# A change to a kernel

A Trainium2 kernel in Tile. Each change is traced through the code before it is run; then its result is given, and at the end why.

## The inputs

From the reference program:

~~~python
D_MODEL = 1024
BATCH = 1
SEQ = 128
DEPTH = 1
DEC_BATCH = 1
DEC_SEQ = 512
PAST_LEN = 128
GRID_W = 64
N_DIR = 2
D_LRU = 1024
LRU_HEADS = 16
LRU_BLOCK = D_LRU // LRU_HEADS
CONV_W = 4
LRU_C = 8.0
D_S5 = 512
S5_GROUP = 16
S5_GROUPS = D_S5 // S5_GROUP
S5_STATE = 64
D_FF = 2816
EPS = 1e-6
kernel_name = "hybrid_rglru_s5_diffusion_step"
~~~

The reference program's inputs, by name, type and shape:

~~~text
x_prompt: float32 [1, 128, 1024]
x_sample: float32 [1, 512, 1024]
c: float32 [1, 1024]
state_lru: float32 [1, 1, 2, 1024]
state_s5_re: float32 [1, 1, 2, 32, 64]
state_s5_im: float32 [1, 1, 2, 32, 64]
c_ctx: float32 [1024]
w_mod: float32 [1, 1024, 6144]
b_mod: float32 [1, 6144]
g_pre_mix: float32 [1, 1024]
g_post_mix: float32 [1, 1024]
g_pre_ffn: float32 [1, 1024]
g_post_ffn: float32 [1, 1024]
w_in: float32 [1, 1024, 2560]
conv_w: float32 [1, 4, 1024]
conv_b: float32 [1, 1024]
lru_w_r: float32 [1, 2, 16, 64, 64]
lru_b_r: float32 [1, 2, 1024]
lru_w_i: float32 [1, 2, 16, 64, 64]
lru_b_i: float32 [1, 2, 1024]
lru_lambda: float32 [1, 2, 1024]
s5_a_re: float32 [1, 2, 32, 64]
s5_a_im: float32 [1, 2, 32, 64]
s5_log_dt: float32 [1, 2, 32]
s5_b_re: float32 [1, 2, 32, 64, 16]
s5_b_im: float32 [1, 2, 32, 64, 16]
s5_c_re: float32 [1, 2, 32, 16, 64]
s5_c_im: float32 [1, 2, 32, 16, 64]
s5_d: float32 [1, 512]
s5_w_glu: float32 [1, 512, 512]
s5_b_glu: float32 [1, 512]
w_proj_lru: float32 [1, 1024, 1024]
w_proj_s5: float32 [1, 512, 1024]
w_gate: float32 [1, 1024, 2048]
b_gate: float32 [1, 2048]
w_out: float32 [1, 1024, 1024]
w_ff_in: float32 [1, 1024, 5632]
w_ff_out: float32 [1, 2816, 1024]
~~~

## The kernel

This version passes the check below. Parts that the changes do not touch are left out, as marked.

~~~python
import math
from collections import deque
from contextlib import ExitStack
import concourse.bass as bass
import concourse.tile as tile
from concourse import mybir
from concourse.masks import make_identity
from concourse._compat import with_exitstack
F32 = mybir.dt.float32
F32R = mybir.dt.float32r
AF = mybir.ActivationFunctionType
ALU = mybir.AluOpType
# ... lines 13 to 16 left out
NP = 128
NS = 512
T = NP + NS
HT = T // 2
TW = 648
TS = T + 2
# ... lines 23 to 33 left out
def hybrid_step_kernel(ctx: ExitStack, tc: tile.TileContext, A, y_prompt, y_sample, o_lru, o_re, o_im):
    nc = tc.nc
    PE, ACT, DVE, POOL, SP = nc.tensor, nc.scalar, nc.vector, nc.gpsimd, nc.sync
    ctx.enter_context(tc.manual_schedule())
    cp = ctx.enter_context(tc.tile_pool(name="const", bufs=1, side="left"))
    wp = ctx.enter_context(tc.tile_pool(name="weights", bufs=3, side="left"))
    hp = ctx.enter_context(tc.tile_pool(name="hn", bufs=2, side="left"))
    tp = ctx.enter_context(tc.tile_pool(name="tok", bufs=20, side="left"))
    psm = tc.tile_pool(name="ps", bufs=4, space=PSUM)
    ps = psm.__enter__()
    dp = ctx.enter_context(tc.tile_pool(name="dram", bufs=1, space=DRAM))
    def tt(out, a, b, op, eng=None):
        (eng or DVE).tensor_tensor(out=out, in0=a, in1=b, op=op)
    def act(out, in_, func, **kw):
        ACT.activation(out=out, in_=in_, func=func, **kw)
# ... lines 49 to 51 left out
        return ps.tile([128, 1024], F32, tag="q", name=name)
    def ttile(name, shape=(128, TW), dt=F32, pool=None):
        return (pool or tp).tile(list(shape), dt, tag="t", name=name)
# ... lines 55 to 75 left out
    POOL.memset(halfpi, math.pi / 2)
# ... lines 77 to 81 left out
    def keep_busy(n, src=None):
        q = psq("busy")
        src = ident if src is None else src
# ... lines 85 to 88 left out
    def unit(src, shape, split=True):
        units.append({"src": src, "shape": list(shape), "split": split})
        return len(units) - 1
    def fetch_to(n):
        while state["fetched"] < min(n, state["cap"]):
            u = units[state["fetched"]]
            pool, tag, bufs = u.get("rawpool", (wp, "raw", 4))
            u["raw"] = pool.tile(u["shape"], F32, tag=tag, bufs=bufs, name="raw")
            SP.dma_start(out=u["raw"], in_=u["src"])
            state["fetched"] += 1
    def split_next(eng=None, lo_eng=None, late=None):
        while state["split"] < len(units):
            i = state["split"]
            u = units[i]
            state["split"] += 1
            if not u["split"]:
                continue
            fetch_to(i + 1)
            pool, bufs = u.get("pool", (wp, 3))
            u["hi"] = pool.tile(u["shape"], F32R, tag="wh", bufs=bufs, name="wh")
            u["lo"] = pool.tile(u["shape"], F32R, tag="wl", bufs=bufs, name="wl")
            if eng is None:
                act(u["hi"], u["raw"], AF.Copy)
            else:
                eng.tensor_copy(out=u["hi"], in_=u["raw"])
            if late is None:
                tt(u["lo"], u["raw"], u["hi"], ALU.subtract, lo_eng)
            else:
                late.append(lambda: tt(u["lo"], u["raw"], u["hi"], ALU.subtract))
            fetch_to(i + 5)
            return True
        return False
    def use(i, ahead=2, eng=None):
        while True:
            done = [j for j in range(state["split"], len(units)) if units[j]["split"]]
            nxt = done[0] if done else len(units)
            n_ahead = sum(units[j]["split"] for j in range(i + 1, nxt))
            if nxt > i and (n_ahead >= ahead or not done):
                break
            split_next(eng)
        return units[i]["hi"], units[i]["lo"]
    def split_act(hi, lo, src, hi_eng="act", lo_eng=None):
        if hi_eng == "act":
            act(hi, src, AF.Copy)
        else:
            hi_eng.tensor_copy(out=hi, in_=src)
        tt(lo, src, hi, ALU.subtract, lo_eng)
    def mtile(q, w, x, ks, first=True, last=True, halves=(0, 1), ht=HT):
        n = len(ks)
        for a, k in enumerate(ks):
            wh, wl = w[a]
            xh, xl = x[k]
            for b, (ww, xx) in enumerate(((wh, xh), (wh, xl), (wl, xh))):
                for h in halves:
                    e = xx.shape[-1] if h else ht
                    mm(q[:, 512 - ht + h * ht:512 - ht + e], ww, xx[:, h * ht:e],
                       first and a == 0 and b == 0, last and a == n - 1 and b == 2)
    def wblocks(i, n=KD, c0=0, ahead=2, eng=None):
        hi, lo = use(i, ahead, eng)
        return [(hi[:, k, c0:c0 + 128], lo[:, k, c0:c0 + 128]) for k in range(n)]
    def colmajor(w, c0, n=128):
        return w[:, c0:c0 + n].rearrange("(k p) c -> p k c", p=128)
    w_in, w_gate, w_mod = A["w_in"][0], A["w_gate"][0], A["w_mod"][0]
    w_plru, w_ps5, w_out = A["w_proj_lru"][0], A["w_proj_s5"][0], A["w_out"][0]
    w_ffi, w_ffo, w_glu = A["w_ff_in"][0], A["w_ff_out"][0], A["s5_w_glu"][0]
    U_XS = [unit(colmajor(w_in, 2048 + m * 128), (128, KD, 128)) for m in range(4)]
    U_G, U_MOD = [], {1: [], 2: []}
    def mod_units(g, k):
        for a in range(2):
            c0 = g * 2048 + a * 1024
            U_MOD[g].append(unit(w_mod[k * 128:(k + 1) * 128, c0:c0 + 1024], (128, 1024), split=False))
    GO = [m for m in range(16) if m != 7] + [7]
    for m in range(15):
        U_G.append(unit(colmajor(w_gate, GO[m] * 128), (128, KD, 128)))
        if 6 <= m < 14:
            mod_units(1, m - 6)
    U_XA, U_GA = [], []
    U_GLU = None
    for c in range(0, 8, 2):
        for j in range(2):
            U_XA.append(unit(colmajor(w_in, (c + j) * 128), (128, KD, 128)))
        for j in range(2):
            U_GA.append(unit(colmajor(w_in, 1024 + (c + j) * 128), (128, KD, 128)))
            if c + j == 1:
# ... lines 173 to 186 stand in the diff
            U_PL[part, m] = unit(colmajor(w_plru, m * 128), (128, KD, 128))
        elif part == "a":
            U_PL[part, m] = unit(w_plru[0:KP * 128, m * 128:(m + 1) * 128].rearrange("(k p) c -> p k c", p=128),
                                 (128, KP, 128))
        else:
            U_PL[part, m] = unit(w_plru[KP * 128:, 0:NP1 * 128].rearrange("(k p) c -> p k c", p=128),
                                 (128, KD - KP, NP1 * 128))
    U_FI = []
    for m in range(KFF):
        U_FI.append([unit(colmajor(w_ffi, c), (128, KD, 128), split=m < 3) for c in (m * 128, DFF + m * 128)])
    U_FO = [[unit(w_ffo[b * 256:(b + 1) * 256, h * 512:(h + 1) * 512].rearrange("(k p) c -> p k c", p=128),
                  (128, 2, 512)) for b in range(KFF // 2)] for h in range(2)]
    s5p = tc.tile_pool(name="s5", bufs=1, side="right")
    s5 = s5p.__enter__()
    stp = tc.tile_pool(name="start", bufs=1, side="right")
    st = stp.__enter__()
    crow = ttile("crow")[0:16, 0:128]
    SP.dma_start(out=crow[0:8], in_=A["c_ctx"].rearrange("(k p) -> k p", p=128))
    SP.dma_start(out=crow[8:16], in_=A["c"][0].rearrange("(k p) -> k p", p=128))
    lr = st.tile([64, N5], F32, name="lr")
    li = st.tile([64, N5], F32, name="li")
    ldt = st.tile([64, 1], F32, name="ldt")
    ACT.dma_start(out=ldt, in_=A["s5_log_dt"][0].rearrange("d (g o) -> (d g) o", o=1))
    ACT.dma_start(out=lr, in_=A["s5_a_re"][0].rearrange("d g p -> (d g) p"))
    ACT.dma_start(out=li, in_=A["s5_a_im"][0].rearrange("d g p -> (d g) p"))
    def htile(name, dt, n):
        return hp.tile([128, KD * TS], dt, tag="H", name=name)[:, 0:n]
    xall = htile("xall", F32, 5 * D).rearrange("p (i c) -> p i c", i=5)
    ball = htile("ball", F32, 5 * D)
    br = ball[0:64, 0:3072].rearrange("p (a b) -> p a b", a=3)
    for i in range(5):
        SP.dma_start(out=xall[:, i], in_=A["x_prompt"][0] if i == 0 else A["x_sample"][0, (i - 1) * 128:i * 128, :])
    def b_load():
        for i, nm in enumerate(("s5_b_re", "s5_b_im", "s5_b_re")):
            ACT.dma_start(out=br[:, i, :], in_=A[nm][0].rearrange("d g p h -> (d g) (p h)"))
    rows = ttile("rows")
    vrow, h0row, srow, brow = rows[:, 0:128], rows[0:64, 128:256], rows[0:16, 256:384], rows[0:56, 384:512]
    POOL.dma_start(out=brow[0:48], in_=A["b_mod"][0].rearrange("(k p) -> k p", p=128))
    POOL.dma_start(out=brow[48:56], in_=A["g_pre_mix"][0].rearrange("(k p) -> k p", p=128))
    VOFF = {}
    off = 0
    DVE.memset(vrow, 0.0)
    for name, n in (("g_pre_ffn", 8), ("conv_w", 32), ("conv_b", 8), ("s5_d", 4),
                    ("s5_b_glu", 4), ("b_gate", 16), ("lru_b_r", 16), ("lru_b_i", 16), ("lru_lambda", 16)):
        src = A[name][0]
        if len(src.shape) == 2:
            src = src.rearrange("a (k p) -> (a k) p", p=128)
        else:
            src = src.rearrange("(k p) -> k p", p=128)
        POOL.dma_start(out=vrow[off:off + n], in_=src)
        VOFF[name] = off
        off += n
    POOL.dma_start(out=srow, in_=A["state_lru"][0, 0].rearrange("d (k p) -> (d k) p", p=128))
    POOL.dma_start(out=h0row[0:32], in_=A["state_s5_re"][0, 0].rearrange("d (g a) p -> (d g) (a p)", a=2))
    POOL.dma_start(out=h0row[32:64], in_=A["state_s5_im"][0, 0].rearrange("d (g a) p -> (d g) (a p)", a=2))
    wm, wmg = {}, []
    def wm_load(a, k, tag):
        if tag == "gp1":
            if not wmg:
                wmg.append(s5.tile([128, 4, 1024], F32, tag="gp1", name="wmg"))
            t = wmg[0][:, k % 4]
        else:
            t = wp.tile([128, 1024], F32, tag=tag, bufs=4 if tag == "raw" else 3, name="wm")
        SP.dma_start(out=t, in_=w_mod[k * 128:(k + 1) * 128, a * 1024:(a + 1) * 1024])
        wm[a, k] = t
    for k, tag in enumerate(("raw", "raw", "wh", "wl", "wh", "wl", "wh", "wl")):
        wm_load(1, k, tag)
    fetch_to(2)
    cst = cp.tile([128, KD, 32], F32, name="cst")
    DVE.memset(cst, 0.0)
    ct_ = ttile("ctanh")[0:16, 0:128]
    act(ct_, crow, AF.Tanh, scale=0.5)
    DVE.scalar_tensor_tensor(out=ct_, in0=ct_, scalar=1.0, in1=crow, op0=ALU.add, op1=ALU.mult)
    q = psq("q_c")
    transpose(q[:, 0:16], ct_)
    DVE.tensor_scalar(out=cst[:, :, 0:2], in0=q[:, 0:16].rearrange("p (s k) -> p k s", s=2), scalar1=0.5,
                      scalar2=None, op0=ALU.mult)
    dt = st.tile([64, 1], F32, name="dt")
    act(dt, ldt, AF.Exp)
    rr = st.tile([64, 12, N5], F32, name="rr")
# ... lines 267 to 275 left out
    def b_layout(i):
# ... lines 277 to 280 left out
        late_b.append(lambda d: act(B2[i][d], qv[:, d], AF.Copy) if i else DVE.tensor_copy(out=B2[i][d], in_=qv[:, d]))
# ... lines 282 to 351 left out
    POOL.memset(BB[:, 64], 0.0)
# ... lines 353 to 355 left out
        Gt.append(s5.tile([128, 2, 16, 8, H5], F32, tag=f"gp{d}", name=f"Gt{d}"))
# ... lines 357 to 396 left out
        bg.append((1.2, lambda d=d: bn_make(d)))
        bg.append((2.1, lambda d=d: cmul(d, gslot(d, 0), bn[d], FST[:, 0, 64:96], FX)))
# ... lines 399 to 422 left out
    def mod0_done(a, q, fill=None):
        row = ttile("mrow")[:, 0:256]
        act(row, q[:, 0:256], AF.Copy)
# ... lines 426 to 436 left out
    def mod_step(g, k, w):
        if k == 0:
            mq[g] = psq("q_m")
        for j in range(4):
            mm(mq[g][32 * j:32 * j + 32, 0:512], cst[:, k, :],
               w[j // 2][:, (j % 2) * 512:(j % 2) * 512 + 512], k == 0, k == KD - 1)
# ... lines 443 to 453 left out
    def mod_row(g):
        row = ttile("mrow")[:, 0:512]
        act(row, mq[g][:, 0:512], AF.Copy)
        return row
    def mod_done(g, pre=None, row=None):
        row = mod_row(g) if row is None else row
# ... lines 460 to 472 left out
    def mod_raw(g, k):
        fetch_to(U_MOD[g][2 * k + 1] + 1)
        return [units[U_MOD[g][2 * k + a]]["raw"] for a in range(2)]
    def vec_columns():
# ... lines 477 to 481 left out
        act(V, q[:, 0:128], AF.Copy)
        act(h0, q[:, 128:144], AF.Copy)
        act(bmt, q[:, 144:200], AF.Copy)
        act(s0, q[:, 512:576].rearrange("p (a b) -> p a b", a=2), AF.Copy)
# ... lines 486 to 494 left out
    for k in range(KD + 1):
        if k < KD:
# ... lines 497 to 500 left out
            if k in (4, 6):
                DVE.tensor_copy(out=t[:, 0:T], in_=q[:, 0:T])
            else:
                act(t[:, 0:T], q[:, 0:T], AF.Copy)
# ... lines 505 to 514 left out
    split_next(late=late)
# ... lines 516 to 535 left out
    def hn_make(k):
        t = xnT[k]
        seg = ((0, NP), (NP, T))
        for s, (a, b) in enumerate(seg):
            act(hnh[:, k, a:b], t[:, a:b], AF.Copy, scale=sc[:, 0, k, s:s + 1])
# ... lines 541 to 546 left out
    split_next()
# ... lines 548 to 581 left out
    def c_tables():
        for i, dst in enumerate((P0, Q0)):
            q = psq("q_cc")
            for o in range(8):
                transpose(q[:, o * 128:(o + 1) * 128], cr[:, o, i:i + 2, :])
            dv = dst.rearrange("p g h -> p (g h)")
            if i == 0:
                act(dv[0:64], q[0:64], AF.Copy)
                act(dv[64:128], q[64:128], AF.Copy, scale=-1.0)
            else:
                act(dv, q, AF.Copy)
    Ud = dp.tile([G5, H5, 8, NCH], F32, name="Ud")
    U = [ttile(f"U{i}") for i in range(4)]
    def Ug(g):
        return U[g // 8][:, (g % 8) * NCH:(g % 8 + 1) * NCH]
    def shift(q, bias=None, eng=None):
        b = cp.tile([128, 2], F32, tag="shift", bufs=2, name="shift")
        if eng is DVE:
            DVE.tensor_copy(out=b, in_=q[:, 832:834])
        elif bias is None:
            act(b, q[:, 832:834], AF.Copy)
        else:
            act(b, q[:, 832:834], AF.Identity, bias=bias)
        return b
    def seg_act(out, q, func, b):
        for s, (lo_, hi_) in enumerate(((0, NP), (NP, T))):
            act(out[:, lo_:hi_], q[:, 192 + lo_:192 + hi_], func, bias=b[:, s:s + 1])
    def xs_out(m, q):
        xu = ttile("xu")
        v = xu.rearrange("p (j c) -> p j c", c=NCH)
        DVE.memset(v[:, :, 16:17], 0.0)
        b = shift(q)
        act(v[:, :, 0:16], q[:, 192:320].rearrange("p (c j) -> p j c", j=8), AF.Identity, bias=b[:, 0:1])
        DVE.tensor_scalar(out=v[:, :, 17:81], in0=q[:, 320:832].rearrange("p (j c) -> p j c", j=8),
                          scalar1=b[:, 1:2], scalar2=None, op0=ALU.add)
        SP.dma_start(out=Ud[8 * m:8 * m + 8].rearrange("g h j c -> (g h) (j c)"), in_=xu)
    def u_load(m):
        for j in range(8):
            SP.dma_start(out=U[m][16 * j:16 * j + 16].rearrange("h (g c) -> h g c", c=NCH),
                         in_=Ud[8 * m:8 * m + 8, :, j, :].rearrange("g h c -> h g c"))
    xq = [psq(f"q_xs{m}") for m in range(2)]
    qm = psq("q_m")
    for k in range(KD):
        for m in range(2):
            w = [(units[U_XS[m]]["hi"][:, k], units[U_XS[m]]["lo"][:, k])]
            mtile(xq[m], w, hn, [k], first=k == 0, last=k == KD - 1, halves=(0,))
        mod0_step(0, k, qm)
        if k == 3:
            w2 = wblocks(U_XS[2], ahead=0)
            bg_run(5.4)
    mod0_done(0, qm)
    for i, nm in enumerate(("s5_c_re", "s5_c_im", "s5_c_re")):
        SP.dma_start(out=cr[:, :, i, :], in_=A[nm][0].rearrange("d (o g) h p -> (g h) (d o) p", g=8))
    shv = mod0[:, 0]
    DVE.tensor_copy(out=hnh[:, :, T:TS], in_=shv)
    tt(hnl[:, :, T:TS], shv, hnh[:, :, T:TS], ALU.subtract)
    xq.append(psq("q_xs2"))
    mtile(xq[2], w2, hn, range(KD), halves=(0,))
    softplus_exp()
    bg_run(4)
    for m in range(2):
        mtile(xq[m], wblocks(U_XS[m], ahead=0), hn, range(KD), halves=(1,))
        if m == 0:
            split_next()
        bg_run(2.4 + 1.0 * m)
        if m:
            u_load(m - 1)
        xs_out(m, xq[m])
    mtile(xq[2], w2, hn, range(KD), halves=(1,))
    w = wblocks(U_XS[3])
    bg_run(2.4)
    u_load(1)
    xs_out(2, xq[2])
    q = psq("q_xs")
    mtile(q, w, hn, range(KD))
    bg_run(6.6)
    u_load(2)
    xs_out(3, q)
    c_tables()
    stp.__exit__(None, None, None)
    fp = tc.tile_pool(name="scan", bufs=1, side="right")
# ... lines 663 to 671 stand in the diff
            ACT.dma_start(out=gd[GO[m]], in_=g[:, 0:T])
        return g[:, 0:T]
    def state_stage(d):
        bmt = {}
        def prep(p):
            q = psq("q_bt")
            for e in range(2):
                for ri in range(2):
                    transpose(q[:, (e * 2 + ri) * 128:(e * 2 + ri + 1) * 128],
                              Gt[d][:, ri, 2 * p + e].rearrange("p j h -> p (j h)"))
            b = ttile("bmt")
            act(b[:, 0:512], q[:, 0:512], AF.Copy)
            bmt[p] = b
        prep(0)
        yield
        prep(1)
        for lo_, n in ((0, 6), (6, 6), (12, 4)):
            q = psq("q_s")
            for gp in range(lo_, lo_ + n):
                p, e = divmod(gp, 2)
                for ri in range(2):
                    for a in range(2):
                        o = (e * 2 + ri) * 128 + a * 64
                        c = ri * 512 + (gp - lo_) * NCH
                        mm(q[64 * a:64 * a + 64, c:c + NCH], bmt[p][:, o:o + 64], Ug(2 * gp + a), True, True)
                if e and p < 6:
                    prep(p + 2)
            bg_run(2.6 if n == 6 else 1.6)
            src = q.rearrange("p (r c) -> p r c", r=2)[:, :, 0:n * NCH].rearrange("p r (g c) -> p r g c", c=NCH)
            dst = F[:, :, 16 * d + lo_:16 * d + lo_ + n]
            if d == 0:
                DVE.tensor_copy(out=dst[:, 0, :, 1:82], in_=src[:, 0])
                act(dst[:, 1, :, 1:82], src[:, 1], AF.Copy)
            else:
                for r in range(2):
                    for a, b, o in ((0, 16, 1), (17, 81, 18)):
                        dv, sv = dst[:, r, :, o:o + b - a], src[:, r, :, a:b][:, :, ::-1]
                        if r == 0:
                            DVE.tensor_copy(out=dv, in_=sv)
                        else:
                            act(dv, sv, AF.Copy)
        yield
    def scan_setup():
        DVE.memset(F[:, :, :, 0:1], 0.0)
        DVE.tensor_copy(out=F[:, :, :, 17], in_=s0)
    t1 = fpool.tile([128, 2, 32, 2], F32, name="sc1")
    t2 = fpool.tile([128, 2, 32, 2], F32, name="sc2")
    def scan_step(c):
        if c < 16:
            Hc, Hn = F[:, :, :, c::17][:, :, :, 0:2], F[:, :, :, c + 1::17][:, :, :, 0:2]
            n = 2
        else:
            Hc, Hn = F[:, :, :, 17 + c:18 + c], F[:, :, :, 18 + c:19 + c]
            n = 1
        if n == 1:
            t = t1.rearrange("p a g c -> p (a g c)").rearrange("p (a b g) -> p a b g", a=2, b=2)
            h, o = Hc[:, :, :, 0], Hn[:, :, :, 0]
            tt(t, h.unsqueeze(1).to_broadcast([128, 2, 2, 32]), MX, ALU.mult)
            tt(o, o, t[:, :, 0], ALU.add)
            tt(o, o, t[:, :, 1], ALU.add)
            return
        a, b = t1[:, :, :, 0:n], t2[:, :, :, 0:n]
        re = PR[:, 8, 64:96].unsqueeze(1).unsqueeze(3).to_broadcast([128, 2, 32, n])
        im = AX[:, 1].unsqueeze(3).to_broadcast([128, 2, 32, n])
        tt(a, Hc, re, ALU.mult)
        tt(b, Hc[:, ::-1], im, ALU.mult)
        tt(Hn, Hn, a, ALU.add)
        tt(Hn, Hn, b, ALU.add)
    def p_step(d, k, ab):
        a, b = [t[:, 0:512].rearrange("p (g h) -> p g h", h=H5) for t in ab]
        s = slice(32 * d, 32 * d + 32)
        tt(a, P0[:, s], PR[:, k, s].unsqueeze(2).to_broadcast([128, 32, H5]), ALU.mult)
        tt(b, Q0[:, s], PI[:, k, s].unsqueeze(2).to_broadcast([128, 32, H5]), ALU.mult)
        tt(Pt[d][:, :, k - 1 if d else 8 - k, :], a, b, ALU.subtract)
    Kd = dp.tile([G5, 32, 15 * H5], F32, name="Kd")
    dmask = s5.tile([128, 8, H5], F32, name="dmask")
    dcol = s5.tile([128, 8], F32, name="dcol")
    def k_setup():
        POOL.memset(dcol, 0.0)
        for j in range(4):
            POOL.dma_start(out=dcol[32 * j:32 * j + 16],
                           in_=A["s5_d"][0].rearrange("(q j h o) -> j h q o", q=8, j=4, o=1)[j])
        for j in range(4):
            tt(dmask[32 * j:32 * j + 32],
               ident[32 * j:32 * j + 32, 32 * j:32 * j + 16].unsqueeze(1).to_broadcast([32, 8, H5]),
               dcol[32 * j:32 * j + 32].unsqueeze(2).to_broadcast([32, 8, H5]), ALU.mult, POOL)
    def k_stage(qi):
# ... lines 759 to 770 left out
        act(kt, q[:, 0:240], AF.Copy)
# ... lines 772 to 783 left out
        Pt.append(s5.tile([128, 32, 8, H5], F32, tag=f"gp{d}", name=f"Pt{d}"))
# ... lines 785 to 787 left out
    gate_job(0)
# ... lines 789 to 792 left out
    next(sg0)
    bg_run(1.0)
    next(sg0)
    p_start(0)
    for k in range(1, 9):
        bg.append((2.1, lambda k=k: p_step(0, k, pab)))
    for d in range(2):
        bg.append((2.1, lambda d=d: bb_make(d)))
    for m in range(1, 3):
        gate_job(m)
        bg_run(GB)
    bg_run(upto="G1")
    next(sg1)
    gate_job(3)
    bg_run(GB)
    next(sg1)
# ... lines 809 to 812 left out
        bg.append((2.1, lambda k=k: p_step(1, k, pab)))
# ... lines 814 to 816 left out
    for m in range(4, 14):
        gate_job(m)
# ... lines 819 to 821 left out
        if m < 12:
            mod_step(1, m - 4, mod_raw(1, m - 4))
# ... lines 824 to 833 left out
    def y_states(ct):
        Hst = []
        for d in range(2):
# ... lines 837 to 839 left out
            for ri in range(2):
                for a in range(2):
                    for (o, n, p0) in (((0, 81, 0),) if d == 0 else ((0, 16, 0), (17, 64, 17))):
# ... lines 843 to 846 left out
                        if (ri + a) % 2:
                            act(dv, sv, AF.Copy)
                        else:
                            DVE.tensor_copy(out=dv, in_=sv)
            if d:
                POOL.memset(hv[:, :, :, 16:17], 0.0)
            Hst.append(h)
        return Hst
    def y_mm(ct, tks, Hst):
        ysb = [ttile(f"ysb{a}") for a in range(2)]
        for half in range(2):
# ... lines 858 to 867 left out
            for a in range(2):
                src = q[0:NCH, 0:512].rearrange("p (g j h) -> p j g h", g=4, j=8)[:, ::-1][:, 4 * a:4 * a + 4]
                dst = ysb[a][0:NCH, 0:512].rearrange("p (j g h) -> p j g h", j=4, g=8)[:, :, 4 * half:4 * half + 4]
                if a:
                    act(dst, src, AF.Copy)
# ... lines 873 to 875 left out
    def y_out(ct, ysb):
# ... lines 877 to 883 left out
        act(v[:, NP:T].rearrange("p (a j c) -> p a j c", a=2, j=4), qv[:, :, :, 17:81], AF.Gelu_apprx_tanh)
# ... lines 885 to 901 left out
    def lru_x(c, q):
        x = ttile("xap", pool=lps[-1])
        POOL.memset(x[:, 0:2], 0.0)
        POOL.memset(x[:, 130:133], 0.0)
        POOL.memset(x[:, 645:648], 0.0)
# ... lines 907 to 918 left out
    def lru_ul(c):
# ... lines 920 to 922 left out
        act(uh, u, AF.Copy)
        tt(ul, u, uh, ALU.subtract)
        fr[c] += (uh, ul)
    def lru_w(c):
        wh = ttile("lwh", dt=F32R, pool=lp)[:, 0:512].rearrange("p (a c) -> p a c", a=4)
        wl = ttile("lwl", dt=F32R, pool=lp)[:, 0:512].rearrange("p (a c) -> p a c", a=4)
        act(wh, lw[c % 2], AF.Copy)
# ... lines 930 to 937 left out
    def lru_gelu(c, q):
        g = ttile("gel")[:, 0:T]
        seg_act(g, q, AF.Gelu_apprx_tanh, shift(q))
        gel[c] = g
    def lru_raw(c, q):
        g = ttile("gel")[:, 0:T]
# ... lines 944 to 947 left out
        u, uh, ul, wh, wl = fr[c]
# ... lines 949 to 960 left out
    def lru_iu(c):
        u = fr.pop(c)[0]
        for d in range(2):
            tt(bk[c][d, 1], bk[c][d, 1], u, ALU.mult)
    def lru_decay(cs, between=None, then=None):
        ta = {}
        for c in cs:
            for d in range(2):
                ta[c, d] = ttile("ta", pool=lp)[:, 0:644]
                act(ta[c, d], bk[c][d, 0], AF.Tanh, scale=sp[:, 0, d * 8 + c:d * 8 + c + 1])
        if between:
            between()
        for c in cs:
            for d in range(2):
                act(bk[c][d, 0], bk[c][d, 0], AF.Exp, scale=sp[:, 1, d * 8 + c:d * 8 + c + 1])
        if then:
            then()
        for c in cs:
            for d in range(2):
                t = ta[c, d]
                act(t, t, AF.Sqrt)
        return ta
    def lru_drive(ta, cs):
        for c in cs:
            for d in range(2):
                t = ta[c, d]
                DVE.scalar_tensor_tensor(out=t, in0=bk[c][d, 0], scalar=1.0, in1=t, op0=ALU.add, op1=ALU.mult)
                tt(bk[c][d, 1], bk[c][d, 1], t, ALU.mult)
    def lru_scan(c):
        r = bk.pop(c)
# ... lines 991 to 1000 left out
        hf, hb = h[0][:, 0:T], h[1][:, 0:T]
        tt(hf, hf, hb, ALU.add)
        bk[c] = hf
    def lru_mul(c):
        tt(bk[c], bk[c], gel.pop(c), ALU.mult)
    def lru_split(c):
        hf = bk.pop(c)
        yh = ttile(f"yah{c}", dt=F32R, pool=lp)[:, 0:T]
        yl = ttile(f"yal{c}", dt=F32R, pool=lp)[:, 0:T]
        act(yh, hf, AF.Copy)
        tt(yl, hf, yh, ALU.subtract)
        ya.append((yh, yl))
        dump(f"ya{c}", hf)
# ... lines 1014 to 1016 left out
    gate_job(14)
# ... lines 1018 to 1028 left out
            hst = y_states(ct + 1)
        xq = lru_xa(ct) if ct < 2 else lru_ga(ct - 2)
        y_out(ct, ysb)
        if ct < 2:
            xs0.append(lru_x(ct, xq))
        else:
            lru_gelu(ct - 2, xq)
    fp.__exit__(None, None, None)
    s5p.__exit__(None, None, None)
    lpool = tc.tile_pool(name="lru", bufs=27, side="right")
    lp = lpool.__enter__()
    lps.append(lp)
    for i in range(2):
        lw.append(lp.tile([128, 4, 128], F32, tag=f"lw{i}", bufs=1, name=f"lw{i}"))
        DVE.memset(lw[i], 0.0)
        lw_fetch(i)
    for ct in range(4):
        v = vs[ct]
        vh = ttile(f"vsh{ct}", dt=F32R, pool=lp)[:, 0:T]
        vl = ttile(f"vsl{ct}", dt=F32R, pool=lp)[:, 0:T]
        DVE.tensor_copy(out=vh, in_=v[:, 0:T])
        tt(vl, v[:, 0:T], vh, ALU.subtract)
        vsh.append((vh, vl))
    yf, ys = [], []
    def glu_job(m):
        q = psq("q_glu")
        mtile(q, wblocks(U_GLU[m // 2], 4, (m % 2) * 128), vsh, range(4))
        g = ttile("sg")[:, 0:T]
        act(g, q[:, 192:832], AF.Sigmoid, bias=vec("s5_b_glu", m))
        tt(g, g, vs[m][:, 0:T], ALU.mult)
        yf.append(g)
        dump(f"ys{m}", g)
    for m in range(4):
        glu_job(m)
        if m % 2:
            lru_conv(m // 2, xs0[m // 2])
            lru_ul(m // 2)
    softplus()
    for c in range(2):
        lru_w(c)
    for c in range(2, 8, 2):
        q = lru_xa(c)
        if c > 2:
            lru_scan(c - 4)
        xs = [lru_x(c, q)]
        q = lru_xa(c + 1)
        if c > 2:
            lru_scan(c - 3)
            lru_mul(c - 4)
            lru_mul(c - 3)
        lru_conv(c, xs[0])
        xs.append(lru_x(c + 1, q))
        lru_gates(c - 2)
        lru_gates(c - 1)
        lru_conv(c + 1, xs[1])
        gq = [lru_ga(c)]
        def front():
            lru_iu(c - 2)
            lru_iu(c - 1)
            for j in range(2):
                lru_ul(c + j)
            for j in range(2):
                lru_w(c + j)
            gq.append(lru_ga(c + 1, ahead=1))
        def s5_split():
            for m, g in enumerate(yf):
                yh = ttile(f"ysh{m}", dt=F32R)[:, 0:T]
                yl = ttile(f"ysl{m}", dt=F32R)[:, 0:T]
                act(yh, g, AF.Copy)
                tt(yl, g, yh, ALU.subtract)
                ys.append((yh, yl))
            split_next()
        if c < 6:
            ta = lru_decay((c - 2, c - 1), front, split_next)
        else:
            ta = lru_decay((c - 2, c - 1), None, lambda: [front(), s5_split()])
        lru_drive(ta, (c - 2, c - 1))
        if c > 2:
            lru_split(c - 4)
            lru_split(c - 3)
# ... lines 1109 to 1116 stand in the diff
    mp = []
# ... lines 1118 to 1126 stand in the diff
        w = [(hi[:, k - k0, c0:c0 + 128], lo[:, k - k0, c0:c0 + 128]) for k in ks]
        mtile(q, w, ya, ks, first, last)
    pl1 = []
    def pl_first(m):
        q = psq("q_pl")
        pl_mm(q, "a", m, range(KP))
# ... lines 1133 to 1157 stand in the diff
    lru_drive(ta, (6, 7))
    for c in (6, 7):
# ... lines 1160 to 1175 stand in the diff
    mt = {}
    def mix_add(m):
        tt(mp[m], pt[m], mp[m], ALU.add, POOL)
        dump(f"m{m}", mp[m])
    def mix_split(m):
        if m == 7:
            mix_add(m)
        mh = ttile(f"mh{m}", dt=F32R)[:, 0:T]
        ml = ttile(f"ml{m}", dt=F32R)[:, 0:T]
        act(mh, mp[m], AF.Copy)
        tt(ml, mp[m], mh, ALU.subtract)
        mt[m] = (mh, ml)
    pt = {}
# ... lines 1189 to 1196 stand in the diff
                for i in range(NP1):
                    q = psq("q_pl")
                    pl_mm(q, "b", i, range(KP, KD))
                    tt(plp[:, i], q[:, 192:832], plp[:, i], ALU.add)
# ... lines 1201 to 1206 stand in the diff
                pt[m] = gts[:, m] if m < 7 else ttile("t7")[:, 0:T]
# ... lines 1208 to 1214 stand in the diff
            transpose(q[0:16, 0:128], nl.rearrange("p d k -> p (d k)"))
            nlo = ttile("nlo", pool=lp)
            DVE.tensor_copy(out=nlo[0:16, 0:128], in_=q[0:16, 0:128])
# ... lines 1218 to 1224 stand in the diff
    wo = wop.__enter__()
    for k in range(3, 8):
        units[U_WO[k]]["pool"] = (wo, 5)
    for k in range(6, 8):
        units[U_WO[k]]["rawpool"] = (wo, "x1", 2)
    G1 = [wo.tile([128, D], F32, tag=f"G1{s}", bufs=1, name=f"G1{s}") for s in range(2)]
    x1d = dp.tile([5, 128, D], F32, name="x1d")
    hn2h = htile("hn2h", F32R, KD * T).rearrange("p (k t) -> p k t", k=KD)
    hn2l = htile("hn2l", F32R, KD * T).rearrange("p (k t) -> p k t", k=KD)
    st2 = cp.tile([128, 5, 4], F32, name="st2")
    xr = {}
    def x_load(i):
        t = wo.tile([128, D], F32, tag="xr", bufs=2, name="xr")
        src = A["x_prompt"][0] if i == 0 else A["x_sample"][0, (i - 1) * 128:i * 128, :]
        SP.dma_start(out=t, in_=src)
        xr[i] = t
    def rstd(o, eng_sum):
        DVE.tensor_scalar(out=o, in0=eng_sum, scalar1=1.0 / D, scalar2=EPS, op0=ALU.mult, op1=ALU.add)
        DVE.reciprocal(out=o, in_=o)
        act(o, o, AF.Sqrt)
    xn2 = {}
    def wo_mm(i, mid):
        q = psq("q_wo")
        tok = slice(128 * i, 128 * i + 128)
        for k in range(KD):
            if k in mid:
                mid[k]()
            if i == 0:
                use(U_WO[k], min(3, 7 - k))
            wh, wl = use(U_WO[k], 0)
            mh, ml = mt[k]
            for b, (xx, ww) in enumerate(((mh, wh), (ml, wh), (mh, wl))):
                for h in range(2):
                    mm(q[:, h * 512:(h + 1) * 512], xx[:, tok], ww[:, h * 512:(h + 1) * 512],
                       k == 0 and b == 0, k == KD - 1 and b == 2)
        return q
    def wo_evac(i, q):
        s = min(i, 1)
        x1 = wo.tile([128, D], F32, tag="x1", bufs=2, name="x1")
        act(x1, q, AF.Square, accum_out=st2[:, i, 0:1])
        rstd(st2[:, i, 1:2], st2[:, i, 0:1])
        DVE.scalar_tensor_tensor(out=x1, in0=q, scalar=st2[:, i, 1:2], in1=G1[s], op0=ALU.mult, op1=ALU.mult)
        tt(x1, x1, xr.pop(i), ALU.add)
        SP.dma_start(out=x1d[i], in_=x1)
        dump(f"x1_{i}", x1)
        w = wo.tile([128, D], F32, tag="xw", bufs=2, name="xw")
        act(w, x1, AF.Square, accum_out=st2[:, i, 2:3])
        rstd(st2[:, i, 3:4], st2[:, i, 2:3])
        DVE.tensor_scalar(out=w, in0=x1, scalar1=st2[:, i, 3:4], scalar2=None, op0=ALU.mult)
        xn2[i] = w
    def hn2_tile(i):
        s = min(i, 1)
        tok = slice(128 * i, 128 * i + 128)
        w = xn2.pop(i)
        q = psq("q_x2")
        for k in range(KD):
            transpose(q[:, k * 128:(k + 1) * 128], w[:, k * 128:(k + 1) * 128])
        w3 = w.rearrange("p (k t) -> p k t", k=KD)
        for k in range(KD):
            DVE.tensor_scalar(out=w3[:, k], in0=q[:, k * 128:(k + 1) * 128], scalar1=sc[:, 1, k, s:s + 1],
                              scalar2=sh[:, 1, k, s:s + 1], op0=ALU.mult, op1=ALU.add)
        for a in range(2):
            ks = slice(4 * a, 4 * a + 4)
            act(hn2h[:, ks, tok], w3[:, ks], AF.Copy)
            tt(hn2l[:, ks, tok], w3[:, ks], hn2h[:, ks, tok], ALU.subtract)
    for i in range(5):
        mid = {7: lambda: hn2_tile(i - 1)} if i else {3: lambda: mix_split(7)}
        if i == 4:
            mid[3] = lambda: [split_next(lo_eng=(DVE, POOL, POOL)[j]) for j in range(3)]
        q = wo_mm(i, mid)
        if i == 4:
            f = [ttile(f"f{k}") for k in range(KD)]
            for k in range(KD):
                tt(f[k][:, 0:512], hn2h[:, k, 0:512], hn2l[:, k, 0:512], ALU.add, POOL)
        if i == 0:
            for s in range(2):
                SP.dma_start(out=G1[s], in_=gsc[0, s:s + 1, :].to_broadcast([128, D]))
            x_load(0)
            x_load(1)
        elif i < 4:
# ... lines 1305 to 1323 left out
    def ff_act(m):
        s = ttile("sl")[:, 0:T]
        a, b = [ffq.pop(j)[:, 128:768] if j < 3 else ffq.pop(j)[:, 192:832] for j in (2 * m, 2 * m + 1)]
# ... lines 1327 to 1339 left out
    lo_t, hi_t = slice(0, HT), slice(HT, T)
# ... lines 1341 to 1345 left out
    def sums(m):
# ... lines 1347 to 1349 left out
        tt(s12[:, 0], rb[:, 0:KH], rb[:, KH:KD], ALU.add, POOL)
        tt(s12[:, 1], s12[:, 0], ra[:, 0:KH], ALU.subtract, POOL)
        tt(s34[:, 0], ra[:, 0:KH], rb[:, 0:KH], ALU.subtract, POOL)
        tt(s34[:, 1], ra[:, KH:KD], s12[:, 1], ALU.subtract, POOL)
        return ra, s12, s34, rb[:, KH:KD]
    def wsplit(src, small=False):
# ... lines 1356 to 1358 left out
        act(hi, src, AF.Copy)
# ... lines 1360 to 1365 left out
    for k in range(KD):
        tt(f[k][:, 512:T], hn2h[:, k, 512:T], hn2l[:, k, 512:T], ALU.add)
    tk = [[ttile("tk")[:, 0:T].rearrange("p (j t) -> p j t", j=2) for j in range(2)] for k in range(KH)]
    for k in range(KH):
# ... lines 1370 to 1373 left out
        tt(b[:, 0], q[:, hi_t], p[:, hi_t], ALU.subtract, POOL)
    for k in range(KH):
        tt(tk[k][1][:, 1], f[k + KH][:, lo_t], tk[k][0][:, 1], ALU.subtract, POOL)
    ff_mm(0, (1,))
    split_next()
    for k in range(KH):
        act(Th[:, 0:2, k], tk[k][0], AF.Copy)
# ... lines 1381 to 1383 left out
    split_next()
    ff_mm(2, (1,))
    def t3_split():
        for k in range(KH):
            act(Th[:, 2, k], tk[k][1][:, 0], AF.Copy)
            tt(Tl[:, 2, k], tk[k][1][:, 0], Th[:, 2, k], ALU.subtract)
    def t4_split():
        for k in range(KH):
            act(hn2h[:, k, hi_t], tk[k][1][:, 1], AF.Copy)
            tt(hn2l[:, k, hi_t], tk[k][1][:, 1], hn2h[:, k, hi_t], ALU.subtract)
    ff_mm(3)
    split_next()
# ... lines 1396 to 1413 left out
    def act_split(m, pool):
        s = acts[m]
        hi, lo = [ttile(f"a{n}{m}", (128, TW if pool is tp else T), F32R, pool)[:, 0:T] for n in "hl"]
        act(hi, s, AF.Copy)
        tt(lo, s, hi, ALU.subtract)
        acts[m] = (hi, lo)
    for m in range(3, KFF):
# ... lines 1421 to 1423 left out
        s = (ttile(f"act{m}") if m < NTP else ttile(f"act{m}", (128, T), pool=fpool))[:, 0:T]
        prod(X, x1[0], B11)
        act(m1, X[:, 0:HT], AF.Copy)
# ... lines 1427 to 1431 left out
        act(m5, Y[:, 0:HT], AF.Copy)
        prod(X, x2[1], T2, False)
        act(u2, X[:, 0:HT], AF.Copy)
# ... lines 1435 to 1438 left out
        else:
            split_next()
        prod(X, x3[0], T3, False)
        act(u3, X[:, 0:HT], AF.Copy)
        if more:
            y2 = wsplit(sm[1])
        else:
            split_next()
        prod(Y, x3[1], B22, False)
        tt(s[:, hi_t], Y[:, 0:HT], u2, ALU.add)
        tt(u3, u3, m5, ALU.add, POOL)
# ... lines 1450 to 1452 left out
        else:
            split_next()
# ... lines 1455 to 1473 left out
        wh, wl = w
# ... lines 1475 to 1515 left out
    for i in (0, 4, 2, 1, 3):
# ... lines 1517 to 1533 left out
        else:
            DVE.scalar_tensor_tensor(out=o0, in0=f0[i], scalar=r, in1=o0, op0=ALU.mult, op1=ALU.add)
            tt(o1, t, o1, ALU.add, POOL)
# ... lines 1537 to 1561 left out
~~~

## The check

Each version is built for the chip and then run in the instruction-level simulator with its race detector on. The run must end, and the outputs must be finite and agree with the reference within bounds. A version can fail by a data race, a semaphore race, a deadlock, NaN or inf, wrong values, a read of memory that it has not written, or a refusal by the build. The simulator fills memory that was never written with NaN and refuses most reads of bytes that still belong to an earlier tile. Tile gives a tile its slot at its first write; tiles of one tag take their slots in the order in which the code first writes them, while other ready work may be reordered; a deadlock over slots is found when the kernel is built.

## Change 1, to the kernel above

~~~diff
--- before.py
+++ after.py
@@ -173,14 +173,17 @@
                 U_GLU = [unit(w_glu[:, m * 256:m * 256 + 256].rearrange("(k p) c -> p k c", p=128), (128, 4, 256))
                          for m in range(2)]
     U_G.append(unit(colmajor(w_gate, GO[15] * 128), (128, KD, 128)))
-    U_PS = [unit(w_ps5[:, m * 256:m * 256 + 256].rearrange("(k p) c -> p k c", p=128), (128, 4, 256))
-            for m in range(4)]
+    U_PS = []
+    for m in range(4):
+        U_PS.append(unit(w_ps5[:, m * 256:m * 256 + 256].rearrange("(k p) c -> p k c", p=128), (128, 4, 256)))
+        if m % 2:
+            mod_units(2, m // 2)
     NP1, KP = 3, 6
     U_PL, U_WO = {}, []
     items = [("a", m) for m in range(NP1)] + [("f", NP1), ("b", 0)] + [("f", m) for m in range(NP1 + 1, 8)]
     for j, (part, m) in enumerate(items + [("o", k) for k in range(8)]):
-        if 2 <= j < 10:
-            mod_units(2, j - 2)
+        if part in "af" and 1 <= j < 8:
+            mod_units(2, len(U_MOD[2]) // 2)
         if part == "o":
             U_WO.append(unit(w_out[m * 128:(m + 1) * 128, :], (128, 1024)))
         elif part == "f":
@@ -663,9 +666,12 @@
     fpool = fp.__enter__()
     F = fpool.tile([128, 2, 32, 82], F32, name="F")
     gd = dp.tile([16, 128, T], F32, name="gd")
-    def gate_job(m, pool=None):
+    def gate_mm(m):
         q = psq("q_g")
         mtile(q, wblocks(U_G[m]), hn, range(KD))
+        return q
+    def gate_job(m, pool=None, q=None):
+        q = gate_mm(m) if q is None else q
         g = ttile("gate", pool=pool)
         seg_act(g, q, AF.Sigmoid, shift(q, vec("b_gate", GO[m])))
         if pool is None:
@@ -1109,8 +1115,8 @@
         for j in range(2):
             (lru_gelu if c < 6 else lru_raw)(c + j, gq[j])
         warm(AF.Sigmoid)
+    gq15 = gate_mm(15)
     gate_t = {}
-    gate_job(15)
     def gate_load(m):
         gate_t[m] = ttile("gld")[:, 0:T]
         POOL.dma_start(out=gate_t[m], in_=gd[m])
@@ -1118,9 +1124,13 @@
     def ps5(m):
         q = psq("q_p5")
         mtile(q, wblocks(U_PS[m // 2], 4, (m % 2) * 128, ahead=0), ys, range(4))
-        t = gate_t.pop(8 + m)
-        tt(t, q[:, 192:832], t, ALU.mult)
-        mp.append(t)
+        mp.append(ttile("mp")[:, 0:T])
+        act(mp[m], q[:, 192:832], AF.Copy)
+        tt(mp[m], mp[m], plp[:, NP1 + m] if m < 8 - NP1 else gate_t.pop(8 + m), ALU.mult, POOL)
+    steps = iter(range(8))
+    def step():
+        k = next(steps)
+        mod_step(2, k, mod_raw(2, k))
     def pl_mm(q, part, m, ks, first=True, last=True):
         hi, lo = use(U_PL[part, 0 if part == "b" else m], 0)
         c0, k0 = (m * 128, KP) if part == "b" else (0, 0)
@@ -1133,25 +1143,31 @@
         act(plp[:, m], q[:, 192:832], AF.Copy)
     split_next()
     lru_gates(6)
+    gate_job(15, q=gq15)
     lru_gates(7)
-    for m in range(8, 14):
-        gate_load(m)
     lru_scan(4)
     lru_scan(5)
     lru_mul(4)
     lru_mul(5)
     plp = htile("plp", F32, KD * T).rearrange("p (m t) -> p m t", m=8)
     gts = htile("gts", F32, KD * T).rearrange("p (m t) -> p m t", m=8)
+    for m in range(8 - NP1):
+        POOL.dma_start(out=plp[:, NP1 + m], in_=gd[8 + m])
+    gate_load(13)
+    gate_load(14)
     for m in range(8):
-        POOL.dma_start(out=gts[:, m], in_=gd[m])
+        ACT.dma_start(out=gts[:, m], in_=gd[m])
     split_next()
-    ps5(0)
     lru_iu(6)
     lru_iu(7)
-    gate_load(14)
-    gate_load(15)
-    ps5(1)
-    ta = lru_decay((6, 7), None, lambda: [lru_split(4), lru_split(5)])
+    def front():
+        split_next()
+        ps5(0)
+        ps5(1)
+        lru_split(4)
+        lru_split(5)
+    ta = lru_decay((6, 7), None, front)
+    step()
     ps5(2)
     split_next()
     ps5(3)
@@ -1160,16 +1176,18 @@
         act(gel[c], gel[c], AF.Gelu_apprx_tanh)
     ps5(4)
     split_next()
+    step()
     ps5(5)
+    gate_load(15)
     lru_scan(6)
+    ps5(6)
     split_next()
-    ps5(6)
+    ps5(7)
     lru_scan(7)
-    ps5(7)
     lru_mul(6)
     lru_mul(7)
     split_next()
-    mod_step(2, 0, mod_raw(2, 0))
+    step()
     pl_first(0)
     lru_split(6)
     lru_split(7)
@@ -1189,8 +1207,8 @@
     for j, (part, m) in enumerate(items):
         if j:
             split_next()
-            if j < 8:
-                mod_step(2, j, mod_raw(2, j))
+            if part in "af" and j < 7:
+                step()
             if part == "a":
                 pl_first(m)
             elif part == "b":
@@ -1201,6 +1219,7 @@
                     tt(plp[:, i], plp[:, i], gts[:, i], ALU.mult)
                     pt[i] = plp[:, i]
                     mix_add(i)
+                mix_split(NP1)
             else:
                 q = psq("q_pl")
                 pl_mm(q, "f", m, range(KD))
@@ -1208,7 +1227,7 @@
                 tt(pt[m], q[:, 192:832], gts[:, m], ALU.mult)
                 if m < 7:
                     mix_add(m)
-                for i in {NP1 + 1: (NP1,), NP1 + 2: (0, 1), NP1 + 3: (2, 4), NP1 + 4: (5,)}.get(m, ()):
+                for i in {NP1 + 1: (0, 1), NP1 + 2: (2, 4), NP1 + 3: (5,), NP1 + 4: (6,)}.get(m, ()):
                     mix_split(i)
         if j == 2:
             q = psq("q_nl")
@@ -1218,7 +1237,6 @@
             SP.dma_start(out=o_lru[0, 0].rearrange("d (k p) -> (d k) p", p=128), in_=nlo[0:16, 0:128])
         if j == 3:
             pre2 = mod_pre(2)
-    mix_split(6)
     fetch_to(state["split"] + 4)
     lpool.__exit__(None, None, None)
     wop = tc.tile_pool(name="wo", bufs=5, side="right")
~~~

### Trace

1. The diff, in order.
 - Unit list: inside the `U_PS` loop `mod_units(2, 0)` follows PS1 and `mod_units(2, 1)` follows PS3; the other pairs go before the "a"/"f" items with 1 <= j < 8. This moves units within the "raw" ring (4 slots).
 - `gate_mm` is split out of `gate_job`; `gq15` holds one "q" PSUM slot (of 4) for longer.
 - `ps5` evacuates by ACT into a new "mp" tile (tag "t") and multiplies on POOL by `plp[:, 3+m]` or a loaded gate. `step()` iterates k over 0..7.
 - `gate_job(15, q=gq15)` sits between `lru_gates(6)` and `lru_gates(7)`. Gates 8..12 are loaded into `plp`; `gts` loads move to the ACT queue.
 - A new `front()` holds a `split_next()`, `ps5(0)`, `ps5(1)` and the two `lru_split` calls.
 - `step()` calls are spread out; `ps5(6)`, `ps5(7)` and `gate_load(15)` move.
 - In the item loop: `step()` for "a"/"f" with j < 7; `mix_split(3)` goes into the "b" arm, and the others shift by one item.

2. Are there eight mod pairs, and eight steps? The items are a0, a1, a2, f3, b0, f4, f5, f6, f7. Pairs: two from `U_PS`, then j = 1, 2, 3, 5, 6, 7, so k = 2..7. That is eight. Steps: after the decay, after `ps5(4)`, before `pl_first(0)`, then j = 1, 2, 3, 5, 6. That is also eight, and `next(steps)` never runs out. Closed.

3. Who writes the gates before `ps5` reads them? `plp` is allocated before the loads and before any `ps5` call. `plp[:, NP1 + m]` for m = 0..4 comes from gd[8..12], and `gate_load(13)`, `(14)`, `(15)` serve m = 5, 6, 7. `GO` is 0..6, 8..15, then 7, so gd[8..15] come from gate jobs 7..14, all earlier in the code. gd[7] comes from `gate_job(15, q=gq15)`, before the ACT load of `gts[:, 7]`. `gate_load(15)` stands before `ps5(7)`. Tile orders these through the tiles.

4. Is the POOL multiply legal? Its operands are `mp[m]`, `plp` and a loaded gate, all in SBUF; PSUM is read only by the ACT copy. The Trainium skill's PSUM page bars GpSimd from PSUM, and this code keeps it out.

5. Are the moved mix calls in order? `mix_split(3)` in "b" (j = 4) follows the f3 item (j = 3), whose `mix_add(3)` set `mp[3]`. `mix_split(6)` at m = 7 follows `mix_add(6)` at m = 6. Both close.

6. Split weights next. `split_next` takes a slot of "wh" and of "wl" from `u.get("pool", (wp, 3))`: three slots each. `gate_mm(15)` calls `wblocks(U_G[15])` with ahead=2, so on return the two split units after G15, PS0 and PS1, are split. At least G15, PS0 and PS1 have then been given slots.

7. How many splits follow before the `wo` pool opens? Passing version: after `pl_first`'s definition, after the `gts` loads, after `ps5(2)`, after `ps5(4)`, before `ps5(6)`, after `lru_mul(7)`: 6. The item loop, `if j: split_next()` with j = 1..8, adds 8. Total 14: PS2, PS3, a0, a1, a2, f3, b0, f4, f5, f6, f7, o0, o1, o2. Mod units are skipped by `if not u["split"]`. The last is o2, which agrees with `for k in range(3, 8): units[U_WO[k]]["pool"] = (wo, 5)`: o0, o1 and o2 fill the three `wp` slots, and o3 onwards belong to `wo`.

8. Changed version: the six straight-line calls remain (the one near `ps5(6)` now stands between `ps5(6)` and `ps5(7)`), and `front()` adds one. None is removed, and the loop still makes 8. Total 15, so the last split, at j = 8, is o3. `use(..., 0)` in `pl_mm` and `ps5` adds none, since the units are already split.

9. What happens to o3? At j = 8 its "pool" is not yet set, because `wo = wop.__enter__()` runs after the loop. So `pool, bufs` is `(wp, 3)`. The wh ring then holds o0, o1, o2, and o3 needs the slot of o0. Who reads o0 last? `wo_mm(i)` for i = 0..4 each does `wh, wl = use(U_WO[k], 0)` for every k, so o0 is read by `wo_mm(4)`. Its slot is free only after that matmul.

10. `wo_mm(0)` at k = 3 reads o3. So o3's write waits for `wo_mm(4)`, k = 0. Could PE run that k = 0 first? `wo_mm(4)` needs a "q" slot; "q" has four, first written in code order. `wo_mm(0)` takes one and cannot finish without o3, and `wo_mm(1)` to `wo_mm(3)` need o3 as well. `hn2_tile(0)` also asks for a "q" before `wo_mm(4)`, and its input needs `wo_evac(0)` of the finished sum. So `wo_mm(4)` cannot start. The cycle: o3 hi → `wo_mm(4)` reads of o0 → "q" slots → `wo_mm(0)` → o3 hi. No reordering opens it.

11. The same surplus shows earlier. In `front()` the split is a0, taking PS1's slot, which `ps5(2)` and `ps5(3)` free. The "q" slots go to `ps5(0)`, `ps5(1)`, `step()` and `ps5(2)`; `ps5(3)` needs a fifth. That comes from `act(mp[0], ...)`, which the code places on ACT after a0's hi copy. With ACT kept in code order this is a cycle already; if ready ACT work may pass the copy, it opens. The one in step 10 does not depend on that.

12. Could an unseen line change the count? The helper `lru_ga` is left out, but G15's ahead=2 fixes a minimum of PS1 split. Any larger state would put the passing version's o3 into `wp` too, with the same cycle, so the passing version pins the count at o2.

13. Weighing: gate data, steps and operands close. The added `split_next()` in `front()` pushes o3 into the three-slot `wp` ring before its own pool is assigned, and the slot wait closes on itself on every schedule. The forecast is a deadlock over slots, found when the kernel is built.

Verdict before the run: it deadlocks (chance of passing: 6 in 100).

### Result

The version deadlocked.

~~~text
DeadlockException: Deadlock detected!
Tile q_p5_4964 (needed by I-4965, InstMatmult from kernel.py::50) is waiting for a slot of tag 'q' of pool 'ps' (bufs=4); all of that tag's slots are held by q_m_4921, q_p5_4853, q_p5_4881, q_p5_4926.
Tile raw_4847 (needed by I-4848, InstDMACopy from kernel.py::97) is waiting for a slot of tag 'raw' (without tag= or offset=, a tile's tag is its name) of pool 'weights' (bufs=4); all of that tag's slots are held by raw_4698, raw_4700, raw_4702, raw_4825.
Tile wh_4843 (needed by I-4845, InstActivation from kernel.py::48) is waiting for a slot of tag 'wh' (without tag= or offset=, a tile's tag is its name) of pool 'weights' (bufs=3); all of that tag's slots are held by wh_4640, wh_4694, wh_4821.
If the tiles on a line above must be live at the same time, raise bufs= for their tag or give some of them another tag.
  line 1576, in kernel: with tile.TileContext(nc) as tc:
~~~

## Trying a fix

Step 11 found this cycle: wh_4843 (bufs=3) waits for PS1's slot, and q_p5_4964 is `ps5(3)`, waiting behind q_p5_4853, q_p5_4881, q_m_4921 and q_p5_4926. Steps 7 and 8 give the surplus split. Dropping the call in `front()` cures both places.

~~~diff
--- before.py
+++ after.py
@@ -1162,5 +1162,4 @@
     lru_iu(7)
     def front():
-        split_next()
         ps5(0)
         ps5(1)
~~~

The copies of `ps5(0)` to `ps5(2)` now precede a0's hi copy on ACT, so `ps5(3)` gets a "q" slot. Fourteen splits remain, ending at o2. The raw ring also closes: a1, a2 and f3 wait for steps 1, 2 and 3, and f6, split at j = 4, waits for step 6 at j = 5, while the three "b" sums fit three free "q" slots. The left-out helpers and the count of "t" tiles remain a risk. Chance of passing: 86 in 100.

The patched version passed the check.

The run confirms that without the call in `front()` the build orders everything and the check passes; it does not test the "q" cycle and the o3 surplus apart, and nothing was run on a chip. The patch cures the fault for the check and keeps the rest of the change, but gives up a0's early split. One could also keep that call below `ps5(1)` and drop a later straight-line one.

## Why change 1 failed

The deciding rule comes from `bufs=4`, `(wp, 3)` and the code order that ACT keeps under `tc.manual_schedule()`: a weight copy may not stand ahead of a PSUM evacuation that must free a slot for the matmul releasing that weight slot. Before the change, `tt(t, q[:, 192:832], t, ALU.mult)` freed the slots of `ps5` on DVE, and `ps5(2)` stood ahead of a0's split.

On a chip. The build stops while the instructions are being ordered, so no program exists and nothing reaches a chip.

The trace in hindsight. The main finding was another cycle than the reported one. Step 11 described the reported one exactly, but conditionally: "if ready ACT work may pass the copy, it opens". The printed `tc.manual_schedule()` speaks against that, and the message shows it closed. Step 13 rests the verdict on the o3 cycle alone and leaves out the cycle at a0, which is met first.

Recounted: eight mod pairs, eight steps, seven straight-line splits plus eight in the loop, 15 against 14 before. These numbers stand. The o3 cycle of steps 8 to 10 was not reported by any run. The patched version returns to 14 splits and so lacks it as well. Step 12 fixed the count without the left-out `lru_ga`; the tile ids in the message agree with it.

To carry over. When a PSUM evacuation moves to an engine that also makes weight copies, or a weight copy is added or moved earlier on such an engine, check in that engine's order whether a copy waiting for a weight slot stands ahead of the evacuations that free PSUM slots for the matmuls releasing that weight slot.
